# A change to a kernel

A Trainium2 kernel in raw Bass. Each change is traced through the code before it is run; then its result is given, and at the end why.

## The inputs

From the reference program:

~~~python
D_MODEL = 2048
BATCH = 1
SEQ = 256
DEPTH = 1
GRID_W = 64
CTX_LEN = 256
N_MIXERS = 2
S5_GROUP = 16
S5_GROUPS = D_MODEL // S5_GROUP
S5_STATE = 64
S5_DT_MIN = 0.001
S5_DT_MAX = 0.1
HG_HEADS = 16
HG_DK = D_MODEL // HG_HEADS
HG_DV = D_MODEL // HG_HEADS
HG_CHUNK = 32
MLP_HIDDEN = 4 * D_MODEL
NORM_EPS = 1e-6
DEPTH_2 = 2
CONV_DIM = D_MODEL // 2
CONV_GROUPS = 8
CONV_GROUP_DIM = CONV_DIM // CONV_GROUPS
CONV_WIDTH = 31
CONV_PAD = (CONV_WIDTH - 1) // 2
SGU_DIM = D_MODEL // 2
SGU_HEADS = 8
SGU_HEAD_DIM = SGU_DIM // SGU_HEADS
CHUNK = 128
IN_DIM = 2 * CONV_DIM + 2 * SGU_DIM
MIX_DIM = CONV_DIM + SGU_DIM
FNET_GROUPS = 8
FNET_GROUP_DIM = D_MODEL // FNET_GROUPS
D_FF = ((8 * D_MODEL + 3 * 256 - 1) // (3 * 256)) * 256
N_EVEN = (DEPTH_2 + 1) // 2
N_ODD = DEPTH_2 // 2
RMS_EPS = 1e-6
LN_EPS = 1e-5
_first_inputs = second_inputs
_narrow_inputs = second_inputs
_drawn_inputs = setup_inputs
def setup_inputs(seed=0):
    out = dict(first_inputs(seed))
    for name, value in second_inputs(seed + 1).items():
        if name != "x":
            out[name + "_2"] = value
    return out
def setup_inputs(seed=0):
    import zlib
    import numpy as np
    out = dict(_drawn_inputs(seed))
    spreads = {}
    factors = {}
    for name, (base, spread) in spreads.items():
        noise = np.random.default_rng([zlib.crc32(name.encode()), seed]).standard_normal(out[name].shape)
        drawn = base * np.exp(spread * noise) if base else spread * noise
        out[name] = __import__('jax').numpy.asarray(drawn.astype(out[name].dtype))
    for name, factor in factors.items():
        out[name] = (out[name] * factor).astype(out[name].dtype)
    return out
~~~

## The kernel

This version passes the check below. Parts that the changes do not touch are left out, as marked.

~~~python
from contextlib import ExitStack
import numpy as np
import concourse.bass as bass
from concourse import mybir
F32 = mybir.dt.float32
F32R = mybir.dt.float32r
I32 = mybir.dt.int32
ALU = mybir.AluOpType
ACT = mybir.ActivationFunctionType
AX = mybir.AxisListType
P = 128
D = 2048
KT = D // P
TOK = 256
L = 8
NCH = TOK // L
GRP, NST = 16, 64
GT = P // GRP
CB = GT
NCB = KT * CB
POW = L + 1
UK, UN = 4, 512
SLOTS = 4
NT = UN // P
EPS = 1e-6
LN_EPS = 1e-5
ds = bass.ds
# ... lines 28 to 50 left out
class Chain:
    def __init__(self, eng, sem, base=0):
        self.eng, self.sem, self.n, self.base = eng, sem, 0, base
    def __call__(self, ins):
        self.n += 1
        return ins.then_inc(self.sem, 1)
    def settle(self):
        self.eng.wait_ge(self.sem, self.base + self.n)
def two_layer_kernel(nc, a, out):
    ctx = ExitStack()
    with ctx:
# ... lines 62 to 77 left out
        xin = whole("xin", [P, KT, 2 * TOK], F32R)
        consts = whole("consts", [P, 2 * P + 1])
        ident, ones, quad = consts[:, 0:P], consts[:, P:2 * P], consts[:, 2 * P:2 * P + 1]
        par = whole("par", [P, 4 * P])
        ada = whole("ada", [P, 4 * KT])
# ... lines 83 to 96 left out
        xc = s5("xc", [64, L, P])
# ... lines 98 to 100 left out
        bpow = s5("bpow", [P, 2, CB, P])
        cpow_at = s5.at
        cpow = [s5(f"cpow{i}", [P, 2, CB, POW * GRP]) for i in range(2)]
        craw_at = s5.at
        craw = s5("craw", [P, 2, 2, NST])
# ... lines 106 to 120 left out
        zt = s5("zt", [NCH, L, P])
# ... lines 122 to 173 left out
        ps = [acc[:, i, :] for i in range(8)]
# ... lines 175 to 177 left out
        xch = [ctx2.rearrange("(c j) d -> c j d", j=L), x2.rearrange("(c j) d -> c j d", j=L)]
        w_mod = a["w_mod"][0].rearrange("(k p) n -> p k n", p=P)
        c_view = [a["s5_c_re"][0].rearrange("d (k g) h p -> k (g h) d p", g=GT),
# ... lines 181 to 222 left out
        x_tile, c_tile = sem("x_tile"), sem("c_tile")
        xt_scaled, xt_done = sem("xt_scaled"), sem("xt_done")
        u_tr, u_sb = sem("u_tr"), sem("u_sb")
        v_done, s_done, y_done = sem("v_done"), sem("s_done"), sem("y_done")
        y_gelu, zt_tr, zt_sb, z_tr, z_hi, z_lo = (sem(n) for n in ("y_gelu", "zt_tr", "zt_sb", "z_tr", "z_hi", "z_lo"))
        c_sel, c_sb, cpow_done = sem("c_sel"), sem("c_sb"), sem("cpow_done")
        k_done, r_sb, r_out, t_in = sem("k_done"), sem("r_sb"), sem("r_out"), sem("t_in")
        bpow_done, e_tr, e_sb, bd_sb = sem("bpow_done"), sem("e_tr"), sem("e_sb"), sem("bd_sb")
        ada_sb, ada_col, ada_done = sem("ada_sb"), sem("ada_col"), sem("ada_done")
        dve_step, pool_step = sem("dve_step"), sem("pool_step")
# ... lines 233 to 287 left out
        def GEMM_SP(sp):
            def unit(u, slot, src, k, col, early=None):
# ... lines 290 to 293 left out
                sp.dma_start(raw[:, slot, :, :], src[:, ds(k * UK, UK), ds(col, UN)]).then_inc(raw_ready[slot], 16)
# ... lines 295 to 299 left out
            sp.wait_ge(z_lo, KT)
            sp.wait_ge(ada_done, KT)
# ... lines 302 to 309 left out
            with sp.Fori(0, MLP_PARTS) as q:
                with sp.Fori(0, 4) as i:
                    block_(32 * q + (4 * i + MLP[0]), w_in, q * (4 * UN) + i * UN)
                with sp.Fori(0, 4) as i:
                    block_(32 * q + (4 * i + (MLP[0] + 16)), w_out, i * UN, q * 4)
            with sp.Fori(0, 8) as i:
                block_(4 * i + AB_IN[0], w_ab_in, i * UN)
# ... lines 317 to 319 left out
            with sp.Fori(0, 4) as i:
                block_(4 * i + AB_OUT[0], w_ab_out, i * UN)
            def ffn(l, base):
                with sp.Fori(0, FULL) as q:
                    with sp.Fori(0, 4) as i:
                        block_(48 * q + (8 * i + base), w_gate[l], q * (4 * UN) + i * UN)
                        block_(48 * q + (8 * i + (base + 4)), w_up[l], q * (4 * UN) + i * UN)
                    with sp.Fori(0, 4) as i:
                        block_(48 * q + (4 * i + (base + 32)), w_down[l], i * UN, q * 4)
                b2 = base + 48 * FULL
                with sp.Fori(0, REST) as i:
                    block_(8 * i + b2, w_gate[l], i * UN + FULL * 4 * UN)
                    block_(8 * i + (b2 + 4), w_up[l], i * UN + FULL * 4 * UN)
                b3 = b2 + 8 * REST
                for v in range(4 * REST):
                    unit(b3 + v, v % SLOTS, w_down[l], 4 * FULL + v % REST, v // REST * UN)
# ... lines 336 to 339 left out
            with sp.Fori(1, 4) as i:
                block_(4 * i + FNET[0], w_fnet, i * UN)
            ffn(1, FFN1[0])
            for t in range(4):
                dh, th = divmod(t, 2)
                sp.wait_ge(final_sb, t + 1)
                sp.dma_start(out[0, th * P:(th + 1) * P, dh * (D // 2):(dh + 1) * (D // 2)],
                             out_rows[:, t, :]).then_inc(out_done, 16)
            sp.wait_ge(out_done, 64)
        def GEMM_PE(pe):
            def block_(u, blk, half, operand, ready=None, units=4, slot0=0):
                pe.wait_ge(folded, blk + 1)
                for k in range(units):
# ... lines 353 to 356 left out
                    for q in range(UK):
                        for n in range(NT):
                            w = slice(q * UN + n * P, q * UN + (n + 1) * P)
# ... lines 360 to 381 left out
            def mixer():
                pe.wait_ge(folded, AB_OUT[1] + 2)
                pe.wait_ge(sgu_in, 32)
                for h in range(8):
                    ins = pe.transpose(ps[5 + h // 4][:, h % 4 * P:(h % 4 + 1) * P], wsr[:, h, :], ident)
# ... lines 387 to 406 left out
                for n in range(2):
                    for h in range(8):
                        ins = pe.transpose(ps[2 * n + h // 4][:, h % 4 * P:(h % 4 + 1) * P], z[:, 24 + h, n * P:(n + 1) * P], ident)
# ... lines 410 to 412 left out
                for h in range(8):
                    for n in range(2):
                        o = ps[4 + h // 2][:, h % 2 * TOK + n * P:h % 2 * TOK + (n + 1) * P]
                        pe.matmul(o, ident[0:8, h:h + 1].broadcast_to([8, P]), sgub[:, :], start=True, stop=False)
# ... lines 417 to 447 left out
            def ffn(base, x0, hid0):
                u0, b0 = base
                def gate_up(u, blk):
                    block_(u, blk, 0, xin, xin_from(x0))
                    block_(u + 4, blk + 1, 1, xin)
# ... lines 453 to 466 left out
            pe.wait_ge(z_lo, KT)
            pe.wait_ge(ada_done, KT)
            for k in range(KT):
                for t in range(2):
                    ins = pe.transpose(ps[k // 2][:, k % 2 * TOK + t * P:k % 2 * TOK + (t + 1) * P], x_rows[:, t, k * P:(k + 1) * P], ident)
                if k % 8 == 7:
                    ins.then_inc(x_rows_tr, 1)
            with pe.Fori(0, 4) as i:
                for j in range(2):
                    block_(8 * i + 4 * j, 2 * i + j, j, xin)
            seam(SEAMS[0])
            with pe.Fori(0, MLP_PARTS) as q:
                with pe.Fori(0, 2) as i:
                    for j in range(2):
                        block_(32 * q + (8 * i + (MLP[0] + 4 * j)), 8 * q + (2 * i + (MLP[1] + j)), j, xin, xin_from(X_SEAM[0]))
# ... lines 482 to 485 left out
            with pe.Fori(0, 4) as i:
                for j in range(2):
                    block_(8 * i + (AB_IN[0] + 4 * j), 2 * i + (AB_IN[1] + j), j, xin, xin_from(X_SEAM[1]))
            mixer()
            with pe.Fori(0, 2) as i:
                for j in range(2):
                    block_(8 * i + (AB_OUT[0] + 4 * j), 2 * i + (AB_OUT[1] + j), j, xin, xin_from(X_MIX))
# ... lines 493 to 496 left out
            with pe.Fori(0, 2) as i:
                for j in range(2):
                    block_(8 * i + (FNET[0] + 4 * j), 2 * i + (FNET[1] + j), j, xin,
# ... lines 500 to 503 left out
            for t in range(4):
                dh, th = divmod(t, 2)
                for k in range(8):
                    pe.wait_ge(xn_ready, NCK * 5 + 2 * dh + k // 4 + 1)
                    ins = pe.transpose(ps[2 * t + k // 4][:, k % 4 * P:(k % 4 + 1) * P], hf[:, 8 * dh + k, th * P:(th + 1) * P], ident)
                ins.then_inc(final_tr, 1)
        def GEMM_ACT(act):
            def split_unit(u, slot, dma, early=False):
# ... lines 512 to 514 left out
                act.activation(w_hi[:, slot, :], raw[:, slot, :, :].rearrange("p k n -> p (k n)"), ACT.Copy).then_inc(hi_ready, 1)
# ... lines 516 to 519 left out
            def seam(s):
# ... lines 521 to 531 left out
                if s.to_xin:
                    for c in range(NCK):
# ... lines 534 to 539 left out
                        act.activation(xin[:, CH * c:CH * (c + 1), 0:TOK], hf[:, CH * c:CH * (c + 1), :], ACT.Copy).then_inc(xin_hi, 1)
            def hidden(n, chunk, half):
                act.wait_ge(h_ready, n + 1)
                act.activation(hid[:, ds(CH * chunk, CH) if not isinstance(chunk, int) else slice(CH * chunk, CH * (chunk + 1)), 0:TOK],
                               tmp[:, half], ACT.Copy).then_inc(hid_hi, 1)
# ... lines 545 to 563 left out
            act.wait_ge(z_lo, KT)
            act.wait_ge(ada_done, KT)
# ... lines 566 to 595 left out
            act.activation(wst[:, :, :], acc[:, 5:7, :].rearrange("p b (h q) -> p (b h) q", q=P), ACT.Copy).then_inc(ws_sb, 1)
# ... lines 597 to 605 left out
            act.activation(vt[:, :, :, :].rearrange("p n h c -> p (n h c)"), acc[:, 0:4, :].rearrange("p b n -> p (b n)"), ACT.Copy).then_inc(v_sb, 1)
            act.wait_ge(conv_normed, 1)
            for c in range(2):
                for k in range(CH * c, CH * (c + 1)):
                    ins = act.activation(z[:, k, :], z[:, k, :], ACT.Silu, bias=par[:, cols["cln_b"] + k:cols["cln_b"] + k + 1],
                                         scale=par[:, cols["cln_g"] + k:cols["cln_g"] + k + 1])
                ins.then_inc(conv_out, 1)
            for c in range(2):
                act.wait_ge(conv_out, c + 1)
                act.activation(xin[:, CH * c:CH * (c + 1), 0:TOK], z[:, CH * c:CH * (c + 1), :], ACT.Copy).then_inc(xin_hi, 1)
            for c in range(2):
                act.wait_ge(gated, c + 1)
                act.activation(xin[:, CH * (c + 2):CH * (c + 3), 0:TOK], z[:, 16 + CH * c:16 + CH * (c + 1), :], ACT.Copy).then_inc(xin_hi, 1)
# ... lines 619 to 625 left out
            for g in range(8):
                act.wait_ge(f2_done, g + 1)
                act.activation(xin[:, 2 * g:2 * g + 2, 0:TOK], ps[4 + g % 2].rearrange("p (k t) -> p k t", k=2), ACT.Copy).then_inc(f_hi, 1)
# ... lines 629 to 634 left out
            for t in range(4):
                act.wait_ge(final_tr, t + 1)
                act.activation(out_rows[:, t, :], acc[:, 2 * t:2 * t + 2, :].rearrange("p b n -> p (b n)"), ACT.Copy).then_inc(final_sb, 1)
        def GEMM_DVE(dve):
            MUL, ADD, SUB = ALU.mult, ALU.add, ALU.subtract
            def split(grp, slots=range(SLOTS)):
                for slot in slots:
                    dve.wait_ge(hi_ready, 4 * grp + (slot + 1))
                    dve.tensor_tensor(w_lo[:, slot, :], raw[:, slot, :, :].rearrange("p k n -> p (k n)"),
                                      w_hi[:, slot, :].bitcast(F32), SUB).then_inc(lo_ready, 1)
# ... lines 645 to 648 left out
            def chunk(c):
                return slice(CH * c, CH * (c + 1)) if isinstance(c, int) else ds(CH * c, CH)
            def rest(dst, src, k, done):
                return dve.tensor_tensor(dst[:, k, TOK:2 * TOK], src, dst[:, k, 0:TOK].bitcast(F32), SUB).then_inc(done, 1)
# ... lines 653 to 657 left out
            def seam(s):
                n = s.n
                if s.post:
                    dve.wait_ge(y_sum, n + 1)
                    rsqrt(n + 1, ps[0][:, 0:TOK], 0, y_ms, y_root, y_rs, D, EPS)
# ... lines 663 to 669 left out
                rsqrt(n + 1, ps[1][:, 0:TOK], 1, x_ms, x_root, x_rs, D, EPS)
                for c in range(NCK + 1):
# ... lines 672 to 675 left out
                    if c and s.to_xin:
                        dve.wait_ge(xin_hi, s.x0 + c)
                        rest(xin, hf[:, chunk(c - 1), :], chunk(c - 1), xin_ready)
# ... lines 679 to 730 left out
            dve.wait_ge(ada_done, KT)
            dve.tensor_tensor(coef[:, 0:KT], ada[:, 0:KT], par[:, cols["mix_post"]:cols["mix_post"] + KT], MUL)
            dve.tensor_tensor(coef[:, 2 * KT:3 * KT], ada[:, 3 * KT:4 * KT], par[:, cols["mlp_post"]:cols["mlp_post"] + KT], MUL)
            dve.scalar_tensor_tensor(coef[:, KT:2 * KT], ada[:, 2 * KT:3 * KT], 1.0, par[:, cols["mlp_pre"]:cols["mlp_pre"] + KT],
# ... lines 735 to 765 left out
            def tap(w, k):
                x = conv_in[:, k, ds(w, TOK)]
                c = par[:, ds(8 * w + (cols["dw_w"] + k), 1)]
                dve.wait_ge(conv_dve, CONV_DVE * w + (k + 1 - CONV_DVE))
                dve.scalar_tensor_tensor(z[:, k, :], x, c, z[:, k, :], MUL, ADD).then_inc(conv_dve, 1)
            def taps(first, last):
                with dve.Fori(first, last) as w:
                    for k in range(CONV_DVE):
                        tap(w, k)
            with dve.Fori(0, 2) as i:
                for j in range(2):
                    split(2 * i + (G + 1 + j))
                    fold(8 * i + (AB_IN[0] + 4 * j + 4), j, z[:, ds(8 * i + 4 * j, 4), :])
            for j in range(4):
                split(G + 5 + j)
                fold(AB_IN[0] + 16 + 4 * j + 4, j % 2, z[:, 16 + 4 * j:20 + 4 * j, :])
                if j == 0:
                    dve.wait_ge(conv_in_ready, 1)
                    dve.wait_ge(pad_zero, 1)
                    for k in range(CONV_DVE):
                        dve.tensor_scalar(z[:, k, :], conv_in[:, k, 0:TOK], par[:, cols["dw_w"] + k:cols["dw_w"] + k + 1],
                                          par[:, cols["dw_b"] + k:cols["dw_b"] + k + 1], MUL, ADD).then_inc(conv_dve, 1)
# ... lines 788 to 798 left out
            dve.tensor_tensor(zv, zv, wide(rs[:, 1, :]), SUB).then_inc(v_centred, 1)
# ... lines 800 to 805 left out
            for k in range(8):
                ins = dve.tensor_scalar(z[:, 24 + k, :], z[:, 24 + k, :], par[:, cols["sln_g"] + k:cols["sln_g"] + k + 1],
                                        par[:, cols["sln_b"] + k:cols["sln_b"] + k + 1], MUL, ADD)
# ... lines 809 to 817 left out
            for c in range(4):
                dve.wait_ge(xin_hi, X_MIX + c + 1)
                rest(xin, z[:, CH * c:CH * (c + 1), :] if c < 2 else z[:, 8 + CH * c:8 + CH * (c + 1), :], chunk(c), xin_ready)
# ... lines 821 to 832 left out
            for g in range(9):
# ... lines 834 to 839 left out
                if g:
                    dve.wait_ge(f_hi, g)
                    rest(xin, ps[4 + (g - 1) % 2].rearrange("p (k t) -> p k t", k=2), slice(2 * g - 2, 2 * g), f_lo)
            G = FNET[0] // 4
            dve.wait_ge(f2_done, 8)
            with dve.Fori(0, 2) as i:
                for j in range(2):
# ... lines 847 to 850 left out
                    for k in range(CH):
                        o = xr[:, ds(8 * i + (4 * j + k), 1), :]
                        ins = dve.scalar_tensor_tensor(o, tmp[:, j, k:k + 1, :], par[:, ds(8 * i + (cols["fnet_b"] + 4 * j + k), 1)], o, ADD, ADD)
# ... lines 854 to 857 left out
        def GEMM_POOL(pool):
# ... lines 859 to 869 left out
            for w in range(W_CONV):
                for k in range(CONV_DVE, 8):
                    x, c = conv_in[:, k, w:w + TOK], par[:, cols["dw_w"] + 8 * w + k:cols["dw_w"] + 8 * w + k + 1]
                    if w == 0:
                        pool.tensor_scalar(z[:, k, :], x, c, par[:, cols["dw_b"] + k:cols["dw_b"] + k + 1],
# ... lines 875 to 880 left out
                    step += 1
            pool.wait_ge(xin_ready, X_MIX + NCK)
            pool.memset(yflat, 0.0).then_inc(y_zero, 1)
            pool.wait_ge(f_lo, 8)
# ... lines 885 to 895 stand in the diff
            sp.dma_start(crow[0:KT, :], rows(a["c_ctx"])).then_inc(const_in, 16)
            sp.dma_start(crow[KT:2 * KT, :], rows(a["c"][0])).then_inc(const_in, 16)
            for n, v in enumerate([a["s5_a_re"], a["s5_a_im"]]):
                sp.dma_start(arow[:, n, :], v[0].rearrange("d (q s) p -> (d q) (s p)", s=2)).then_inc(s5p_in, 16)
# ... lines 900 to 905 left out
            sp.dma_start(bmod_row[:, :], a["b_mod"][0:1, 0:2 * D].broadcast_to([64, 2 * D])).then_inc(rows_in, 16)
            sp.dma_start(gain_row[:, :], a["norm_mix_pre"].broadcast_to([64, D])).then_inc(rows_in, 16)
# ... lines 908 to 911 left out
            for ri in range(2):
                sp.dma_start(craw[:, ri, :, :], c_view[ri][0]).then_inc(c_tile, 16)
# ... lines 914 to 916 left out
            sp.dma_start(rstd_x[:, :], ss_dram.rearrange("(c j) -> c j", j=L)).then_inc(ss_in, 16)
            for s in range(2):
                sp.dma_start(xc[s * NCH:(s + 1) * NCH, :, :], xch[s][:, :, 0:P]).then_inc(x_tile, 16)
            def ada_units(u0, col, first=False):
                for k in range(UK):
                    if not first:
                        sp.wait_ge(ada_unit, u0 + (k + 1 - SLOTS))
                    sp.dma_start(raw[:, k, :, :], w_mod[:, k * UK:(k + 1) * UK, ds(col, UN)]).then_inc(raw_ready[k], 16)
            ada_units(0, D, first=True)
            ada_units(4, 0)
# ... lines 927 to 955 stand in the diff
            sp.wait_ge(ss_out, 16)
            GEMM_SP(sp)
        @block.tensor
        def _(pe):
            pe.wait_ge(const_in, 16 * (3 + len(par_dma)))
            pe.wait_ge(cond_silu, 1)
            pe.transpose(ps[0][:, 0:2 * KT], crow[:, :], ident[0:2 * KT, 0:2 * KT]).then_inc(cond_tr, 1)
            for t in range(4):
                pe.transpose(ps[1][:, t * P:(t + 1) * P], prows[:, t, :], ident).then_inc(par_tr, 1)
            pe.wait_ge(s5p_in, 16 * 6)
            pe.wait_ge(ldt_wide, 1)
            for n in range(3):
                pe.transpose(ps[2][:, n * P:(n + 1) * P], arow[:, n, :], ident).then_inc(a_tr, 1)
# ... lines 969 to 978 left out
            def select_c(n):
                pe.wait_ge(c_tile, 32 * (n + 1))
                for ri in range(2):
                    for d in range(2):
                        for s in range(2):
                            ins = pe.matmul(ps[5][s * NST:(s + 1) * NST, 256 + (2 * ri + d) * 64:256 + (2 * ri + d + 1) * 64],
                                            craw[:, ri, d, :], sel_c[:, s * 64:(s + 1) * 64], start=True, stop=True)
                ins.then_inc(c_sel, 1)
            pe.wait_ge(b_sb, 4)
            select_c(0)
# ... lines 989 to 996 left out
            def ada1_pair(b, first=False):
                for half, bank in ((0, ps[0]), (1, ps[7])):
                    if not first:
                        pe.wait_ge(ada1_sb, 2 * b + half - 1)
                    ada1_block(2 * b + half, bank, None)
            ada1_pair(0, first=True)
            with pe.Fori(1, 3) as b:
# ... lines 1004 to 1009 stand in the diff
                    for r in range(4):
                        ri, cb = divmod(4 * q + r, CB)
                        ins = pe.transpose(ps[3 + q % 2][:, r * P:(r + 1) * P], bpow[:, ri, cb, :], ident)
                    ins.then_inc(e_tr, 1)
            def lag_blocks(n, buf):
                pe.wait_ge(cpow_done, n + 1)
                pe.wait_ge(bd_sb, n + 1)
                for kp in range(GT // 2):
                    for d in range(2):
                        win, to = ((0, 112), (GRP, 0))[d]
                        for ri in range(2):
                            ins = pe.matmul(ps[5][32 * kp:32 * kp + 32, to:to + P],
                                            bd[:, 4 * d + kp, ri, :, :].rearrange("p s h -> p (s h)"),
                                            buf[:, ri, 4 * d + kp, win:win + P],
                                            start=(d + ri == 0), stop=(d + ri == 2), skip_group_check=True)
# ... lines 1025 to 1037 stand in the diff
                ins.then_inc(u_tr, 1)
                pe.wait_ge(u_sb, k + 1)
                pe.wait_ge(e_sb, 4 * (k + 1))
                for ri in range(2):
                    for cb in range(CB):
                        d, kp = divmod(cb, GT // 2)
                        for s in range(2):
                            uv = u[:, 2 * kp + s, :].rearrange("p (q c) -> p q c", q=2)
# ... lines 1046 to 1060 stand in the diff
                    kp, s = divmod(g, 2)
                    o = (ps[6], ps[1])[s][:, kp * NCH:(kp + 1) * NCH]
                    pe.matmul(o, tw[:, g, :], u[:, g, NCH:2 * NCH], start=True, stop=False)
                    for d in range(2):
                        for ri in range(2):
                            sv = st[s * NST:(s + 1) * NST, ri, 4 * d + kp, :]
                            w = GRP * (1 - d)
# ... lines 1068 to 1091 stand in the diff
            act.wait_ge(const_in, 16 * (3 + len(par_dma)))
            act.activation(crow[:, :], crow[:, :], ACT.Silu).then_inc(cond_silu, 1)
            for n in range(4):
                act.wait_ge(xstat_in, 16 * (n + 1))
                act.activation(xstat[:, :], xstat[:, :], ACT.Square, accum_out=ss_sb[:, n:n + 1]).then_inc(xstat_sq, 1)
            def copy_c(n):
                act.activation(ct[:, 0, :, :].rearrange("p b h -> p (b h)"), ps[5][:, 256:384], ACT.Copy)
                act.activation(ct[:, 1, :, :].rearrange("p b h -> p (b h)"), ps[5][:, 384:512], ACT.Copy,
                               scale=-1.0).then_inc(c_sb, 1)
# ... lines 1101 to 1105 left out
            act.wait_ge(c_sel, 1)
            copy_c(0)
            def ada1_copy(b):
                for half, bank in ((0, ps[0]), (1, ps[7])):
                    act.wait_ge(ada_unit, 8 * b + 4 * half + 4)
                    act.activation(sb[:, half, ds(b * UN, UN)], bank[0:64, :], ACT.Copy).then_inc(ada1_sb, 1)
            with act.Fori(0, 3) as b:
                ada1_copy(b)
            def block_diagonal_b(n):
                for s in range(2):
                    r = slice(s * NST, (s + 1) * NST)
                    ins = act.activation(bd[r, :, :, s, :].rearrange("p b r h -> p r b h"), bb[r, :, ds(n * CB, CB), :], ACT.Copy)
                ins.then_inc(bd_sb, 1)
            def copy_e(n):
                for q in range(4):
                    act.wait_ge(e_tr, 4 * n + q + 1)
                    act.activation(ew[:, :, :, :].rearrange("p r b m -> p (r b m)")[:, q * 512:(q + 1) * 512],
                                   ps[3 + q % 2][:, :], ACT.Copy).then_inc(e_sb, 1)
            def normalise_x(n):
                act.wait_ge(x_tile, 32 * (n + 1))
                for j in range(L):
                    ins = act.activation(xt[:, :, j, :], xc[:, j, :].rearrange("c (g h) -> c g h", g=GT), ACT.Copy,
                                         scale=rstd_x[:, j:j + 1])
                ins.then_inc(xt_scaled, 1)
# ... lines 1130 to 1166 stand in the diff
            def tt(o, x, y, op):
                return dve.tensor_tensor(o, x, y, op)
            MUL, ADD, SUB = ALU.mult, ALU.add, ALU.subtract
            def cmul(c, o, x, y, t, done=None):
                c.settle()
# ... lines 1172 to 1176 left out
                c(tt(o[0], o[0], t[0], SUB))
# ... lines 1178 to 1182 left out
            c = Chain(dve, prep)
# ... lines 1184 to 1191 left out
            c(dve.tensor_copy(par[:, :], ps[1][:, :]))
# ... lines 1193 to 1199 left out
            def exp(o, x, t, ti):
# ... lines 1201 to 1203 left out
                c(dve.tensor_scalar(t[0], t[0], MAGIC, -126.0, SUB, ALU.max))
# ... lines 1205 to 1227 left out
            c(dve.tensor_scalar(T[8], T[8], MAGIC, None, SUB))
# ... lines 1229 to 1240 left out
            dve.tensor_scalar(rstd_x[:, :], rstd_x[:, :], 1.0 / D, EPS, MUL, ADD).then_inc(ss_ready, 1)
# ... lines 1242 to 1268 left out
            c(dve.tensor_scalar(T[14], lam[0], 1.0, None, SUB))
# ... lines 1270 to 1280 left out
            c(tt(T[20], T[20], T[21], SUB))
# ... lines 1282 to 1300 left out
            c(tt(bb[:, 0], bb[:, 0], btmp[:, 1], SUB))
# ... lines 1302 to 1322 left out
            powers([ab[:, 2], ab[:, 3]], uu, L)
            cmul(c, un, [ab[:, 2, :, L - 1], ab[:, 3, :, L - 1]], uu, T[16:18])
            c.settle()
            powers([ab[:, 0], ab[:, 1]], un, L)
            c(dve.memset(bd[:, :, :, :, :].rearrange("p b r s h -> p (b r s h)"), 0.0))
# ... lines 1328 to 1334 stand in the diff
                    t = [mz[:, ri].rearrange("p b n -> p (b n)").rearrange("p (b j h) -> p b j h", b=4, j=L) for ri in range(2)]
                    pw = []
                    for ri in range(2):
                        v = lp[:, ri, ds(n * CB + 4 * d, 4), d:d + L]
                        pw.append(v.unsqueeze(3).broadcast_to([P, 4, L, GRP]))
                    bv = [bb[:, ri, ds(n * CB + 4 * d, 4), :].unsqueeze(2).broadcast_to([P, 4, L, GRP]) for ri in range(2)]
                    cmul(c, o, pw, bv, t, bpow_done if d else None)
            def phases(c, n):
                a_, b_ = [[ab[:, 2 * w + ri, ds(n * CB, CB), :] for ri in range(2)] for w in range(2)]
                a_ = [v.unsqueeze(3).broadcast_to([P, CB, L, L]) for v in a_]
                b_ = [v.unsqueeze(2).broadcast_to([P, CB, L, L]) for v in b_]
                v4 = lambda w: [w[:, ri].rearrange("p b (x y) -> p b x y", x=L) for ri in range(2)]
                cmul(c, v4(pt), a_, b_, v4(mz))
                c(tt(r8[:, :, :], r8all[:, ds(n * CB, CB)].unsqueeze(2).broadcast_to([P, CB, 2 * NCH]),
                     mask.unsqueeze(1).broadcast_to([P, CB, 2 * NCH]), MUL))
                c.settle()
            def copy_lags(c, n):
                dve.wait_ge(k_done, n + 1)
# ... lines 1353 to 1355 left out
                dve.scalar_tensor_tensor(mid, eye, par[:, ds(n + cols["s5_d"], 1)], mid, MUL, ADD).then_inc(r_sb, 1)
            c0 = Chain(dve, dve_step)
            dve.wait_ge(tables_ready, 1)
            powers_of_b(c0, 0)
# ... lines 1360 to 1403 stand in the diff
            def tt(o, x, y, op):
                return pool.tensor_tensor(o, x, y, op)
            MUL, ADD, SUB = ALU.mult, ALU.add, ALU.subtract
            def powers_of_c(c, n, buf):
                def pw(ri, flat=False):
                    v = lp[:, :, :, :].rearrange("p r b m -> p (r b) m")[:, ds(n * CB + NCB * ri, CB), :] if flat else lp[:, ri, ds(n * CB, CB), :]
                    return v.unsqueeze(3).broadcast_to([P, CB, POW, GRP])
                def cv(ri):
                    return ct[:, ri].unsqueeze(2).broadcast_to([P, CB, POW, GRP])
                o = [buf[:, ri].rearrange("p b (m h) -> p b m h", m=POW) for ri in range(2)]
                t = ptmp[:, :, :].rearrange("p b (m h) -> p b m h", m=POW)
                for ri in range(2):
                    c(tt(t, cv(1 - ri), pw(1, flat=ri == 1), MUL))
                    c(tt(o[ri], cv(ri), pw(0), MUL))
                    c.settle()
                    ins = tt(o[ri], o[ri], t, (ADD, SUB)[ri])
                    if ri == 0:
                        c(ins)
                        c.settle()
                ins.then_inc(cpow_done, 1)
            def modulation(n, r):
                v = sb[:, :, :].rearrange("c r d -> c (r d)")[:, ds(n * P + r * D, P)]
                return v.rearrange("c (g h) -> c g h", g=GT).unsqueeze(1).broadcast_to([64, L, GT, GRP])
            xt_tok = xt[:, :, :, :].rearrange("c g j h -> c j g h")
            def scale(c, n):
                pool.wait_ge(xt_scaled, n + 1)
# ... lines 1430 to 1432 left out
            c = Chain(pool, pool_prep)
            pool.wait_ge(tables_ready, 1)
            pool.wait_ge(c_sb, 1)
            powers_of_c(c, 0, cpow[0])
            pool.wait_ge(rows_in, 32)
            for b in range(D // UN):
                pool.wait_ge(ada1_sb, 2 * b + 2)
                sc, sh = sb[:, 0, b * UN:(b + 1) * UN], sb[:, 1, b * UN:(b + 1) * UN]
                c(tt(sc, sc, bmod_row[:, D + b * UN:D + (b + 1) * UN], ADD))
# ... lines 1442 to 1444 left out
                c(tt(sc, sc, gain_row[:, b * UN:(b + 1) * UN], MUL))
                c.settle()
                tt(sh, sh, bmod_row[:, b * UN:(b + 1) * UN], ADD).then_inc(mod_ready, 1)
            pool.wait_ge(mod_ready, D // UN)
            c = Chain(pool, pool_step)
# ... lines 1450 to 1464 stand in the diff
def kernel(**inputs):
    from concourse.bacc import Bacc
    from concourse.bass_utils import run_bass_kernel_spmd
    arrays = {name: value for name, value in inputs.items() if value.size}
# ... lines 1469 to 1472 left out
    out = nc.dram_tensor("out_0_dram", (1, TOK, D), F32, kind="ExternalOutput").ap()
# ... lines 1474 to 1476 left out
~~~

## The check

Each version is built for the chip and then run in the instruction-level simulator with its race detector on. The run must end, and the outputs must be finite and agree with the reference within bounds. A version can fail by a data race, a semaphore race, a deadlock, NaN or inf, wrong values, a read of memory that it has not written, or a refusal by the build. The simulator fills memory that was never written with NaN and refuses most reads of bytes that still belong to an earlier tile.

## Change 1, to the kernel above

~~~diff
--- before.py
+++ after.py
@@ -885,11 +885,13 @@
             pool.memset(yflat, 0.0).then_inc(y_zero, 1)
         block = ctx.enter_context(nc.Block())
         def s5_loop(eng, tile):
-            with eng.Fori(0, KT // 2 - 1) as i:
-                tile(2 * i, 0, True, True)
-                tile(2 * i + 1, 1, True, True)
-            tile(KT - 2, 0, True, False)
-            tile(KT - 1, 1, False, False)
+            tile(0, 0, KT - 1, False)
+            tile(1, 1, KT - 2, True)
+            with eng.Fori(1, KT // 2 - 2) as i:
+                tile(2 * i, 0, KT, True)
+                tile(2 * i + 1, 1, KT, True)
+            for k in range(KT - 4, KT):
+                tile(k, k % 2, KT - 1 - k, True)
         @block.sync
         def _(sp):
             sp.dma_start(consts[:, :], a["c_main"]).then_inc(const_in, 16)
@@ -927,29 +929,42 @@
             for b in range(1, 4):
                 ada_units(8 * b, b * UN + D)
                 ada_units(8 * b + 4, b * UN)
-            def toeplitz(n):
+            def load_c(n):
+                for ri in range(2):
+                    sp.dma_start(craw[:, ri, :, :], c_view[ri][n]).then_inc(c_tile, 16)
+            def load_x(n):
+                for s in range(2):
+                    sp.dma_start(xc[s * NCH:(s + 1) * NCH, :, :], xch[s][:, :, ds(n * P, P)]).then_inc(x_tile, 16)
+            def toeplitz(n, first=False):
+                if not first:
+                    sp.wait_ge(t_in, 16 * L * n)
                 sp.wait_ge(r_sb, n + 1)
                 sp.dma_start(r_dram.rearrange("g h m -> (g h) m"), rw[:, :]).then_inc(r_out, 16)
+                if not first:
+                    sp.wait_ge(y_done, n)
                 sp.wait_ge(r_out, 16 * (n + 1))
                 for j in range(L):
                     sp.dma_start(tw[j * GRP:(j + 1) * GRP, :, :],
                                  r_dram[:, :, (L - 1 - j) * GRP:(2 * L - 1 - j) * GRP].rearrange("g h m -> h g m")
                                  ).then_inc(t_in, 16)
-            toeplitz(0)
             sp.wait_ge(c_sel, 1)
-            for ri in range(2):
-                sp.dma_start(craw[:, ri, :, :], c_view[ri][1]).then_inc(c_tile, 16)
-            def tile(k, _, nxt, nxt2):
-                if nxt2:
-                    sp.wait_ge(c_sel, k + 2)
-                    for ri in range(2):
-                        sp.dma_start(craw[:, ri, :, :], c_view[ri][k + 2]).then_inc(c_tile, 16)
-                ada_units(4 * k + 32, k * UN + 2 * D)
-                if nxt:
-                    sp.wait_ge(xt_scaled, k + 1)
-                    for s in range(2):
-                        sp.dma_start(xc[s * NCH:(s + 1) * NCH, :, :], xch[s][:, :, ds((k + 1) * P, P)]).then_inc(x_tile, 16)
-                    sp.wait_ge(y_done, k + 1)
+            load_c(1)
+            toeplitz(0, first=True)
+            ada_units(32, 2 * D)
+            sp.wait_ge(xt_scaled, 1)
+            load_x(1)
+            sp.wait_ge(c_sel, 2)
+            load_c(2)
+            def tile(k, _, left, before):
+                if left >= 2:
+                    sp.wait_ge(xt_scaled, k + 2)
+                    load_x(k + 2)
+                if left >= 1:
+                    ada_units(4 * k + 36, (k + 1) * UN + 2 * D)
+                if left >= 3:
+                    sp.wait_ge(c_sel, k + 3)
+                    load_c(k + 3)
+                if left >= 1:
                     toeplitz(k + 1)
             s5_loop(sp, tile)
             sp.wait_ge(r_out, 16 * KT)
@@ -1004,6 +1019,10 @@
                 ada1_pair(b)
             def transpose_e(n):
                 pe.wait_ge(bpow_done, n + 1)
+                if not isinstance(n, int) or n > 0:
+                    pe.wait_ge(e_sb, 4 * n)
+                    if not isinstance(n, int) or n > 1:
+                        pe.wait_ge(zt_sb, n - 1)
                 for q in range(4):
                     if q >= 2:
                         pe.wait_ge(e_sb, 4 * n + q - 1)
@@ -1025,13 +1044,18 @@
                 ins.then_inc(k_done, 1)
             transpose_e(0)
             lag_blocks(0, cpow[0])
+            pe.wait_ge(c_sb, 1)
+            select_c(1)
             ada1_pair(3)
-            def tile(k, b, nxt, _):
-                if nxt:
-                    pe.wait_ge(r_sb, k + 1)
-                    select_c(k + 1)
+            def output_transposes(n):
+                pe.wait_ge(zt_sb, n + 1)
+                for i in range(L):
+                    ins = pe.matmul(ps[6][:, 256 + i * NCH:256 + (i + 1) * NCH], zt[:, i, :], ident[0:NCH, 0:NCH], start=True, stop=True)
+                ins.then_inc(z_tr, 1)
+            def tile(k, b, left, before):
                 pe.wait_ge(xt_done, k + 1)
-                pe.wait_ge(z_lo, k)
+                if before:
+                    pe.wait_ge(z_lo, k - 1) if not isinstance(k, int) or k > 1 else None
                 for g in range(GT):
                     ins = pe.matmul(ps[6][:, g * 64:(g + 1) * 64], xt[:, g, :, :].rearrange("c j h -> c (j h)"), ident[0:64, 0:64],
                                     start=True, stop=True)
@@ -1046,15 +1070,23 @@
                             ins = pe.matmul(ps[1 + ri][s * NST:(s + 1) * NST, cb * 64:(cb + 1) * 64],
                                             ew[:, ri, cb, s * NST:(s + 1) * NST], uv[:, :, ::-1] if d else uv, start=True, stop=True)
                 ins.then_inc(v_done, 1)
-                if isinstance(k, int) or True:
+                if before:
+                    output_transposes(k - 1)
+                if before:
+                    pe.wait_ge(ada_sb, k)
+                else:
                     pe.wait_ge(ada1_sb, 8)
-                    pe.wait_ge(ada_sb, k)
                 for kk in range(UK):
                     pe.wait_ge(raw_ready[kk], 16 * (k + 9))
                     for q in range(UK):
                         ins = pe.matmul(ps[0][32 * q:32 * q + 32, :], cond[:, kk * UK + q, 32:64], raw[:, kk, q, :],
                                         start=(kk == 0), stop=(kk == UK - 1))
                     ins.then_inc(ada_unit, 1)
+                if left >= 1:
+                    transpose_e(k + 1)
+                if left >= 2:
+                    pe.wait_ge(c_sb, k + 2)
+                    select_c(k + 2)
                 pe.wait_ge(s_done, k + 1)
                 pe.wait_ge(t_in, 16 * L * (k + 1))
                 for g in range(GT):
@@ -1068,24 +1100,22 @@
                             ins = pe.matmul(o, cpow[b][s * NST:(s + 1) * NST, ri, 4 * d + kp, w:w + P],
                                             sv[:, ::-1] if d else sv, start=False, stop=(d + ri == 2))
                 ins.then_inc(y_done, 1)
+                if left >= 1:
+                    pe.wait_ge(r_sb, k + 1)
+                    lag_blocks(k + 1, cpow[1 - b])
                 pe.wait_ge(y_gelu, k + 1)
                 for g in range(GT):
                     kp, s = divmod(g, 2)
                     ins = pe.transpose(ps[3 + g // 4][0:NCH, (g % 4) * P:(g % 4 + 1) * P], ysb[:, s, kp, :], ident)
                 ins.then_inc(zt_tr, 1)
-                pe.wait_ge(zt_sb, k + 1)
-                for i in range(L):
-                    ins = pe.matmul(ps[6][:, 256 + i * NCH:256 + (i + 1) * NCH], zt[:, i, :], ident[0:NCH, 0:NCH], start=True, stop=True)
-                ins.then_inc(z_tr, 1)
                 pe.wait_ge(ada_sb, k + 1)
-                pe.wait_ge(ada_done, k)
+                if before:
+                    pe.wait_ge(ada_done, k)
                 for r in range(NT):
                     ins = pe.matmul(ps[7][:, r:r + 1], adarow[:, r * P:(r + 1) * P], quad, start=True, stop=True)
                 ins.then_inc(ada_col, 1)
-                if nxt:
-                    transpose_e(k + 1)
-                    lag_blocks(k + 1, cpow[1 - b])
             s5_loop(pe, tile)
+            output_transposes(KT - 1)
             GEMM_PE(pe)
         @block.scalar
         def _(act):
@@ -1130,37 +1160,54 @@
             act.wait_ge(tables_ready, 1)
             block_diagonal_b(0)
             copy_e(0)
+            act.wait_ge(c_sel, 2)
+            act.wait_ge(cpow_done, 1)
+            copy_c(1)
+            act.wait_ge(k_done, 1)
+            block_diagonal_b(1)
             ada1_copy(3)
             act.wait_ge(rstd_ready, 1)
             normalise_x(0)
-            def tile(k, b, nxt, _):
+            def copy_output(n):
+                act.wait_ge(z_tr, n + 1)
+                act.activation(xin[:, ds(n, 1), 0:TOK].rearrange("p o (c i) -> p (o i) c", i=L),
+                               ps[6][:, 256:512].rearrange("p (i c) -> p i c", i=L), ACT.Copy).then_inc(z_hi, 1)
+            def tile(k, b, left, before):
                 act.wait_ge(u_tr, k + 1)
+                if before:
+                    act.wait_ge(y_done, k)
                 act.activation(u[:, :, :].rearrange("p g c -> p (g c)"), ps[6][:, :], ACT.Copy).then_inc(u_sb, 1)
-                if nxt:
-                    act.wait_ge(c_sel, k + 2)
-                    act.wait_ge(cpow_done, k + 1)
-                    copy_c(k + 1)
-                    act.wait_ge(k_done, k + 1)
-                    block_diagonal_b(k + 1)
+                if left >= 1:
                     normalise_x(k + 1)
+                if before:
+                    copy_output(k - 1)
                 act.wait_ge(ada_unit, 32 + 4 * (k + 1))
-                act.wait_ge(ada_col, k)
+                if before:
+                    act.wait_ge(ada_col, k)
                 act.activation(adarow[:, :], ps[0][:, :], ACT.Copy).then_inc(ada_sb, 1)
+                if left >= 1:
+                    act.wait_ge(v_done, k + 1)
+                    copy_e(k + 1)
+                if left >= 2:
+                    act.wait_ge(c_sel, k + 3)
+                    act.wait_ge(cpow_done, k + 2)
+                    copy_c(k + 2)
                 act.wait_ge(y_done, k + 1)
                 for s in range(2):
                     ins = act.activation(ysb[:, s, :, :].rearrange("p k c -> p (k c)"), (ps[6], ps[1])[s][:, 0:P], ACT.Gelu_apprx_tanh)
                 ins.then_inc(y_gelu, 1)
+                if left >= 2:
+                    act.wait_ge(k_done, k + 2)
+                    block_diagonal_b(k + 2)
                 act.wait_ge(zt_tr, k + 1)
+                if before:
+                    act.wait_ge(z_tr, k)
                 for half in range(2):
                     ins = act.activation(zt[:, :, half * 64:(half + 1) * 64].rearrange("c i (g h) -> c g i h", g=4),
                                          ps[3 + half][0:NCH, :].rearrange("c (g i h) -> c g i h", g=4, i=L), ACT.Copy)
                 ins.then_inc(zt_sb, 1)
-                act.wait_ge(z_tr, k + 1)
-                act.activation(xin[:, ds(k, 1), 0:TOK].rearrange("p o (c i) -> p (o i) c", i=L),
-                               ps[6][:, 256:512].rearrange("p (i c) -> p i c", i=L), ACT.Copy).then_inc(z_hi, 1)
-                if nxt:
-                    copy_e(k + 1)
             s5_loop(act, tile)
+            copy_output(KT - 1)
             GEMM_ACT(act)
         @block.vector
         def _(dve):
@@ -1328,7 +1375,6 @@
             c.settle()
             dve.tensor_copy(T[0], T[1]).then_inc(tables_ready, 1)
             mzf = [mz[:, ri].rearrange("p b n -> p (b n)") for ri in range(2)]
-            bpf = [bpow[:, 0, 4 * h:4 * h + 4, :].rearrange("p b n -> p (b n)") for h in range(2)]
             def powers_of_b(c, n):
                 for d in range(2):
                     o = [bpow[:, ri, 4 * d:4 * d + 4, :].rearrange("p b (j h) -> p b j h", j=L)[:, :, ::-1] for ri in range(2)]
@@ -1360,44 +1406,52 @@
             dve.wait_ge(bpow_done, 1)
             phases(c0, 0)
             copy_lags(c0, 0)
-            first_steps, tile_steps = c0.n, 8 + 5 + 11 + 8
-            def tile(k, b, nxt, _):
+            first_steps, tile_steps = c0.n, 32
+            def finish(n):
+                dve.wait_ge(ada_col, n + 1)
+                tt(ada[:, ds(n * NT, NT)], ps[7][:, 0:NT], par[:, ds(n * NT, NT)], ADD).then_inc(ada_done, 1)
+                dve.wait_ge(z_hi, n + 1)
+                vw = lambda v: v.rearrange("p o (c i) -> p (o i) c", i=L)
+                tt(vw(xin[:, ds(n, 1), TOK:2 * TOK]), ps[6][:, 256:512].rearrange("p (i c) -> p i c", i=L),
+                   vw(xin[:, ds(n, 1), 0:TOK].bitcast(F32)), SUB).then_inc(z_lo, 1)
+            def tile(k, b, left, before):
                 c = Chain(dve, dve_step, first_steps + k * tile_steps)
+                if left >= 1:
+                    dve.wait_ge(e_tr, 4 * (k + 1))
+                    powers_of_b(c, k + 1)
+                    dve.wait_ge(bpow_done, k + 2)
                 dve.wait_ge(v_done, k + 1)
                 vr, vi = ps[1][:, :], ps[2][:, :]
                 co, si = [pt[:, ri].rearrange("p b n -> p (b n)") for ri in range(2)]
                 c(tt(mzf[0], vr, co, MUL))
-                c(tt(bpf[0], vi, si, MUL))
                 c(tt(mzf[1], vi, co, MUL))
-                c(tt(bpf[1], vr, si, MUL))
-                c.settle()
-                c(tt(mzf[0], mzf[0], bpf[0], ADD))
-                c(tt(mzf[1], mzf[1], bpf[1], SUB))
+                c.settle()
+                c(tt(vi, vi, si, MUL))
+                c(tt(vr, vr, si, MUL))
+                c.settle()
+                c(tt(mzf[0], mzf[0], vi, ADD))
+                c(tt(mzf[1], mzf[1], vr, SUB))
                 c.settle()
                 for ri in range(2):
                     c(dve.tensor_tensor_scan(mzf[ri], r8[:, :, :].rearrange("p b n -> p (b n)"), mzf[ri], 0.0, MUL, ADD))
                 c.settle()
-                dve.wait_ge(y_done, k)
+                if before:
+                    dve.wait_ge(y_done, k)
                 z = [mz[:, ri, :, NCH - 1:2 * NCH - 1] for ri in range(2)]
                 w = [pt[:, ri, :, NCH - 1:2 * NCH - 1] for ri in range(2)]
-                t = [bpow[:, ri, :, 0:NCH] for ri in range(2)]
+                t = [ps[1 + ri].rearrange("p (b n) -> p b n", b=CB)[:, :, 0:NCH] for ri in range(2)]
                 cmul(c, [st[:, 0], st[:, 1]], z, w, t, s_done)
-                if nxt:
+                if left >= 1:
                     dve.wait_ge(s_done, k + 1)
-                    powers_of_b(c, k + 1)
-                    dve.wait_ge(bpow_done, k + 2)
                     phases(c, k + 1)
-                dve.wait_ge(ada_col, k + 1)
-                tt(ada[:, ds(k * NT, NT)], ps[7][:, 0:NT], par[:, ds(k * NT, NT)], ADD).then_inc(ada_done, 1)
-                dve.wait_ge(z_hi, k + 1)
-                vw = lambda v: v.rearrange("p o (c i) -> p (o i) c", i=L)
-                tt(vw(xin[:, ds(k, 1), TOK:2 * TOK]), ps[6][:, 256:512].rearrange("p (i c) -> p i c", i=L),
-                   vw(xin[:, ds(k, 1), 0:TOK].bitcast(F32)), SUB).then_inc(z_lo, 1)
-                if nxt:
+                if before:
+                    finish(k - 1)
+                if left >= 1:
                     dve.wait_ge(r_out, 16 * (k + 1))
                     copy_lags(c, k + 1)
                     assert c.n == tile_steps, c.n
             s5_loop(dve, tile)
+            finish(KT - 1)
             GEMM_DVE(dve)
         @block.gpsimd
         def _(pool):
@@ -1450,15 +1504,19 @@
             scale(c, 0)
             c.settle()
             shift(0)
+            pool.wait_ge(c_sb, 2)
+            powers_of_c(c, 1, cpow[1])
             first, tile_steps = c.n, 6
-            def tile(k, b, nxt, _):
-                if nxt:
-                    c = Chain(pool, pool_step, first + k * tile_steps)
-                    pool.wait_ge(c_sb, k + 2)
-                    pool.wait_ge(y_done, k)
+            def tile(k, b, left, before):
+                c = Chain(pool, pool_step, first + k * tile_steps)
+                if left >= 1:
                     scale(c, k + 1)
-                    powers_of_c(c, k + 1, cpow[1 - b])
+                    c.settle()
                     shift(k + 1)
+                if left >= 2:
+                    pool.wait_ge(c_sb, k + 3)
+                    pool.wait_ge(y_done, k + 1)
+                    powers_of_c(c, k + 2, cpow[b])
                     assert c.n == tile_steps, c.n
             s5_loop(pool, tile)
             GEMM_POOL(pool)
~~~

### Trace

1. Hunks in order.
 - `s5_loop`: tiles 0 and 1 peeled, Fori over i=1..5 (k=2..11), then k=12..15; arguments `left`, `before`.
 - SP: `load_c`, `load_x`, `toeplitz` with waits on `t_in` and `y_done`; prefetch runs two tiles ahead for `xc`, three for `craw`.
 - PE: `transpose_e` (ps[3], ps[4]) moves before y; `select_c` (ps[5]) moves from the start of the tile to behind the ada matmuls, now for k+2; `output_transposes` (ps[6], columns 256:512) moves into the next tile; `select_c(1)` is in the prologue.
 - ACT: `copy_c`, `block_diagonal_b`, `copy_e` and `copy_output` are moved.
 - DVE: `powers_of_b(k+1)` moves first; products go in place in ps[1], ps[2]; `finish` lags one tile.
 - Pool: `powers_of_c(k+2, cpow[b])`.

2. Does the loop cover 16 tiles? 0, 1, then 2..11, then 12..15, with `left` 3, 2, 1, 0 at the end. Tile 0 has left=15 and tile 1 has left=14. Parity matches `k % 2`. Coverage is complete.

3. SP at k=0, prologue first. `load_c(1)` follows c_sel>=1, and `toeplitz(0)` needs r_sb>=1. `ada_units(32)` needs ada_unit 29..32, which `ada1_pair(3)` gives. `load_x(1)` needs xt_scaled 1. c_sel 2 comes from the prologue `select_c(1)`. In tile 0, `load_x(2)` waits xt_scaled 2 (ACT tile 0), `ada_units(36)` waits ada_unit 33..36 (PE tile 0), and `load_c(3)` waits c_sel 3 (PE tile 0 `select_c(2)`). `toeplitz(1)` waits t_in 128, r_sb 2 and y_done 1. Each of these has its producer in tile 0.

4. Can the engines lock at tile 0? PE `transpose_e(1)` needs bpow_done 2; DVE gives it after e_tr 4, which the prologue gave. ACT `copy_e(1)` needs v_done 1 and e_tr 5..8. PE `select_c(2)` needs c_sb 2, from the prologue. PE y needs s_done 1 and t_in 128. `lag_blocks(1, cpow[1])` needs r_sb 1, cpow_done 2 (pool prologue) and bd_sb 2 (ACT prologue). ACT's k_done 2 follows from that, and PE's wait on y_gelu 1 sits after `lag_blocks`. There is no cycle.

5. Middle trip k=5. PE wants z_lo 4, from `finish(3)` in DVE tile 4. `output_transposes(4)` wants zt_sb 5, from ACT tile 4. ACT `copy_output(4)` waits z_tr 5, issued before PE asks for ada_sb 6. DVE `finish(4)` waits ada_col 5 and z_hi 5; PE's ada_done 5 is met by it. For `copy_lags(c, 6)`, r_out 96 comes from `toeplitz(5)` in SP tile 4. k_done 7 comes from PE tile 5, which needs cpow_done 7 (pool tile 4) and bd_sb 7 (ACT tile 4). All are reachable.

6. Last trip k=15: left=0, so only `finish(14)` runs inside and `finish(15)` after. `output_transposes(15)` waits zt_sb 16 and `copy_output(15)` z_tr 16. The tail reaches z_lo 16, ada_done 16.

7. SBUF reuse. `u` is overwritten only after y_done k. `ew` is overwritten after v_done k+1. `bpow` is overwritten after e_tr 4(k+1), and DVE no longer keeps temporaries there. `zt` waits z_tr k. `tw` waits y_done n. For `cpow[b]`, pool waits y_done k+1, after the last reader of buffer b. `ct` waits cpow_done k+2. `xt` at k+1 is rewritten after u_tr k+1. Byte for byte these are ordered.

8. Are the new DVE operands legal? `tt(vi, vi, si, MUL)` has one PSUM and one SBUF input with fp32 output. The Trainium skill's PSUM page allows at most one PSUM tensor input, and 4-byte writes. `tt(mzf[0], mzf[0], vi, ADD)` also has one. In `cmul` the temporaries are PSUM; the printed `tt(o[0], o[0], t[0], SUB)` takes one PSUM input. Its other lines are left out, but the roles of o, x, y and t fit. The chain count stays 32.

9. PSUM bytes of ps[6]. u(k) fills 0:512 and is read before u_sb; `output_transposes(k-1)` then writes 256:512, and y(k) writes 0:128. No bytes are lost, and z_lo k-1 protects the older copy before u(k). By bytes this holds, but banks need a separate look, since the PSUM page states that two different engines on one bank and quadrant collide even at disjoint columns.

10. Does anything order DVE's read of ps[6] with PE's y? DVE in tile k issues `cmul(..., s_done)`, then `phases(c, k + 1)`, then `finish(k - 1)`, which reads `ps[6][:, 256:512]` and increments z_lo to k. PE before y waits `s_done, k + 1` and `t_in, 16 * L * (k + 1)`. Earlier PE waits include zt_sb k, bpow_done k+2 and c_sb k+2. All can be met before `finish(k-1)`. At k=1, PE writes `o = (ps[6], ps[1])[s][:, ...]` once s_done is 2 while DVE may be reading ps[6] for `finish(0)`. Nothing orders them. In the earlier code z_tr followed y in the same tile, and the next ps[6] write waited z_lo k.

11. ps[5] in the prologue. `lag_blocks(0, cpow[0])` increments k_done to 1, and DVE `copy_lags(c0, 0)` then reads its lag block. PE goes on with `pe.wait_ge(c_sb, 1)`, already met, and `select_c(1)` writes `ps[5][..., 256:512]`. c_tile 64 needs only c_sel 1, long past. The old `pe.wait_ge(r_sb, k + 1)` stood before `select_c`; now it stands only before the later `lag_blocks`. So PE writes bank 5 unordered with DVE's read of it. ACT `copy_c(1)`, after c_sel 2 and cpow_done 1, also reads bank 5 with no order against DVE.

12. ps[5] in the tile. ACT `copy_c(k + 2)` reads 256:512 after c_sel k+3. PE after y needs r_sb k+1, cpow_done k+2 and bd_sb k+2 for `lag_blocks(k+1)`, none of which implies c_sb k+3. This is another unordered bank pair. `select_c(k+2)` against `copy_lags(k)` is ordered through bpow_done k+2.

13. ps[3] and ps[4]: `transpose_e(k+1)` waits e_sb 4(k+1) and zt_sb k; y transposes wait y_gelu, after `copy_e(k+1)` in ACT order. ps[1]: DVE's temporaries end with s_done, ACT's gelu with y_gelu. ps[0] and ps[7] are covered by ada_sb and ada_done.

14. Weighing: progress, byte ownership and arithmetic appear sound. Same-bank access by different engines is left without a semaphore in banks 5 and 6, first met at `select_c(1)` against `copy_lags(c0, 0)`. The forecast is a PSUM bank conflict reported as a data race. The doubt is whether the detector judges disjoint columns of one bank as a conflict; if it goes by bytes alone, the version should pass.

Verdict before the run: it fails with a data race (chance of passing: 37 in 100).

### Result

The version deadlocked.

~~~text
DeadlockException: Deadlock detected!
simulate(): machine quiescent with 49 timeline(s) still parked — deadlock:
  core 0 I-10105: parked on SemWait { wait: SyncWait { sync_type: semaphore, id: 137, ant_name: Some("v_done"), wait_mode: sem_ge_imm, wait_value: Some(1), wait_reg: None }, receive_overhead_ns: 7 }
  core 0 I-12998: parked on SemWait { wait: SyncWait { sync_type: semaphore, id: 128, ant_name: Some("ada1_sb"), wait_mode: sem_ge_imm, wait_value: Some(8), wait_reg: None }, receive_overhead_ns: 35 }
[cut]
~~~

## Trying a fix

DVE waits for `v_done` 1 in tile 0; the wait for `ada1_sb` 8 is likely Pool's, at b=3. The message is cut, so the ring comes from the code. SP, before `load_c(1)`, issues `ada_units(28, ...)`, whose first wait is `ada_unit` 25. PE gives that count in `ada1_pair(3)`, but the change puts `select_c(1)` before it, and that waits for `c_tile` 64, which only `load_c(1)` supplies. ACT stalls on `c_sel` 2, before `ada1_copy(3)`. Step 3 missed this ring. `ada1_pair(3)` has to come first; it needs only `ada1_sb` 6, already given, so moving the PE call suffices and SP's stream can stay. The same change dropped bank orders in steps 10 to 12: `r_sb` 1, `z_lo` k and `c_sb` k+3 restore them on PE.

~~~diff
--- before.py
+++ after.py
@@ -1045,7 +1045,8 @@
             transpose_e(0)
             lag_blocks(0, cpow[0])
+            ada1_pair(3)
+            pe.wait_ge(r_sb, 1)
             pe.wait_ge(c_sb, 1)
             select_c(1)
-            ada1_pair(3)
             def output_transposes(n):
                 pe.wait_ge(zt_sb, n + 1)
@@ -1088,4 +1089,6 @@
                     pe.wait_ge(c_sb, k + 2)
                     select_c(k + 2)
+                if before:
+                    pe.wait_ge(z_lo, k)
                 pe.wait_ge(s_done, k + 1)
                 pe.wait_ge(t_in, 16 * L * (k + 1))
@@ -1103,4 +1106,6 @@
                 if left >= 1:
                     pe.wait_ge(r_sb, k + 1)
+                    if left >= 2:
+                        pe.wait_ge(c_sb, k + 3)
                     lag_blocks(k + 1, cpow[1 - b])
                 pe.wait_ge(y_gelu, k + 1)
~~~

PE now reaches `ada_unit` 32 before it wants `c_tile` 64, so SP can pass to `load_c(1)` and ACT to `ada1_copy(3)`. The added waits close no ring: `finish(k - 1)` needs `z_tr` k and `ada_col` k, both before y(k), and `copy_c(k + 2)` precedes ACT's wait for `y_done`. The remaining risk is a race or wrong value that the deadlock hid, likely around the PSUM temporaries of `cmul`, whose lines are partly left out. Chance of passing: 77 in 100.

The patched version passed the check.

The pass confirms that the prologue ring is gone; the patched version was not run on a chip. Moving `ada1_pair(3)` cures it. The try's "has to come first" is too strong: by the printed code, `load_c(1)` put ahead of `ada_units(28, ...)` on SP would open the ring too, though no run tested that. No run tested the version without the three bank waits, so whether the check needs them is unproven. They give up overlap: y(k) now follows `phases(c, k + 1)` and `finish(k - 1)` on DVE, and `lag_blocks(k + 1, ...)` follows `copy_c(k + 2)`. "it needs only `ada1_sb` 6" holds for semaphores in `ada1_pair`; `ada1_block` is left out and likely waits for its weights.

## Why change 1 failed

Each engine meets the waits of its own stream in order, so a DMA queued behind a blocked wait supplies nothing. The rule comes from the code. A chip would hang too: the Trainium skill's page on debugging hangs lists unsatisfiable semaphore waits as a usual cause.

Before the change `select_c(0)` was the only `select_c` call ahead of `ada1_pair(3)`, and SP issues the `craw` loads that it waits for before any `ada_units` call.

The trace in hindsight. Step 3 went wrong. It began SP's prologue at "`load_c(1)` follows c_sel>=1" and skipped the context line above it, `ada_units(8 * b + 4, b * UN)`. It gave `ada_units(32)` its 29 to 32 but never set the 25 to 28 of u0 = 28 beside PE's new order. Its last sentence also misplaces `t_in` 128: `toeplitz(0, first=True)` in SP's prologue gives it, not tile 0.

Step 4 took its prologue products as given, so "There is no cycle" was unearned. Step 11 repeated the error with "c_tile 64 needs only c_sel 1, long past". Step 14 then called progress sound on that ground and forecast a data race instead of the deadlock.

The bank pairs of steps 10 to 12 were never judged by a run: the failing version stopped first, and the patched version orders all of them. Whether the detector would have reported them stays open. The PSUM page's rule on two engines in one bank and quadrant is reason enough to keep that order for a chip.

To carry over. When a wait on a DMA is moved ahead of other work on one engine, walk the DMA-issuing queue from its start to that DMA, evaluating every earlier wait, slot-recycling waits included, and check that none needs the work now placed behind.
